# Hybrid layer: banded and strided attention, spatial gating, gated feed-forward

A Trainium2 kernel in Tile, and a series of changes to it. Each change is traced through the code, then its result is given.

The kernel runs in three parts: input projections with sample attention, prompt attention over eight heads, and an output projection with a gated feed-forward. Fp32 operands are split into a high and a low F32R part, so that two or three matmuls add up to one product in PSUM. The attention part lists 160 items, four strided and sixteen band items per head, and places each stage of an item, each `sgu_*` gating unit and each merge as an event of a step and a phase. The sorted events are issued under `tc.manual_schedule`, which keeps PE, DVE, Activation and Pool in that order, while DMAs on `sync` may move. The PSUM tags "s", "t" and "o" have two slots each, and a slot returns only after the last reader of its tile.

## The inputs

The reference program's inputs, by name, type and shape:

~~~text
x_prompt: float32 [1, 2048, 1024]
x_sample: float32 [8, 4, 1024]
cache_k_win: float32 [1, 8, 2048, 8, 64]
cache_v_win: float32 [1, 8, 2048, 8, 64]
norm1_g: float32 [1, 1024]
w_in: float32 [1, 1024, 2560]
sgu_ln_g: float32 [1, 512]
sgu_ln_b: float32 [1, 512]
sgu_w: float32 [1, 8, 128, 128]
sgu_b: float32 [1, 8, 128]
w_out: float32 [1, 1024, 1024]
norm2_g: float32 [1, 1024]
w_gate: float32 [1, 1024, 2816]
w_up: float32 [1, 1024, 2816]
w_down: float32 [1, 2816, 1024]
rel_bias: float32 [32, 8]
final_g: float32 [1024]
~~~

## The kernel

This version passes the check below. Parts that the changes do not touch are left out, as marked.

~~~python
import math
from contextlib import ExitStack
import numpy as np
import concourse.bass as bass
import concourse.tile as tile
from concourse import mybir
from concourse._compat import with_exitstack
from concourse.masks import make_identity
F32 = mybir.dt.float32
F32R = mybir.dt.float32r
AF = mybir.ActivationFunctionType
OP = mybir.AluOpType
AX = mybir.AxisListType
PSUM = bass.MemoryType.PSUM
DRAM = bass.MemoryType.DRAM
P = 128
T = 2048
NT = T // P
D = 1024
KD = D // P
H = 8
C = 64
DA = 512
FF = 2816
NF = FF // P
SB = 8
ST = 4
SR = SB * ST
WB = 2048
EPS = 1e-6
BIG = 3.0e38
SL = 352
def dap(t, offset, pattern):
    return bass.AP(tensor=t.tensor, offset=t.offset + offset, ap=pattern)
@with_exitstack
def hymba_step(ctx: ExitStack, tc: tile.TileContext, A: dict, O: dict):
    nc = tc.nc
    sync, act, dve, pool, pe = nc.sync, nc.scalar, nc.vector, nc.gpsimd, nc.tensor
    consts = ctx.enter_context(tc.tile_pool(name="consts", bufs=1))
    psum = ctx.enter_context(tc.tile_pool(name="psum", bufs=2, space=PSUM))
    dram = ctx.enter_context(tc.tile_pool(name="dram", bufs=1, space=DRAM))
    def ps_s():
        return psum.tile([P, 2, 512], F32, name="ps_s", tag="s", bufs=2)
    def ps_t():
        return psum.tile([P, 512], F32, name="ps_t", tag="t", bufs=2)
    def ps_o():
        return psum.tile([P, 512], F32, name="ps_o", tag="o", bufs=2)
    qk_d = dram.tile([2, 2, DA, T], F32, name="qk_d")
    v_d = dram.tile([T, H, 2, C], F32, name="v_d")
    cat_d = dram.tile([D, T], F32, name="cat_d")
    o_d = dram.tile([4, DA, T], F32, name="o_d")
    st_d = dram.tile([H, 2, T], F32, name="st_d")
    f_d = dram.tile([H, 2, T], F32, name="f_d")
    l12_d = dram.tile([H, 768], F32, name="l12_d")
    l3_d = dram.tile([H, 256], F32, name="l3_d")
    b12_d = dram.tile([H, P, 640], F32, name="b12_d")
    b3_d = dram.tile([H, P, P], F32, name="b3_d")
    x1_d = dram.tile([T, D], F32, name="x1_d")
    x1s_d = dram.tile([SR, D], F32, name="x1s_d")
    cs_d = dram.tile([SR, D], F32, name="cs_d")
    zs_d = dram.tile([3, SR, DA], F32, name="zs_d")
    ident = consts.tile([P, P], F32, name="ident")
    make_identity(nc, ident)
    g1c = consts.tile([P, KD], F32, name="g1c")
    sync.dma_start(g1c, A["norm1_c"])
    bias_s = consts.tile([P, 3, 1, ST * H], F32, name="bias_s")
    cats = consts.tile([P, KD, 2 * SR], F32R, name="cats")
    def rstd_of(ss, n, rows, width, pl):
        v = pl.tile([P, width], F32, name="rs_v", tag="rs_v", bufs=4)
        r = pl.tile([P, width], F32, name="rs_r", tag="rs_r", bufs=4)
        dve.tensor_scalar(v[:rows], ss, 1.0 / n, EPS, op0=OP.mult, op1=OP.add)
        act.activation(r[:rows], v[:rows], AF.Sqrt)
        dve.reciprocal(r[:rows], r[:rows])
        dve.scalar_tensor_tensor(v[:rows], v[:rows], r[:rows], r[:rows], op0=OP.mult, op1=OP.mult)
        dve.tensor_scalar(v[:rows], v[:rows], -0.5, 1.5, op0=OP.mult, op1=OP.add)
        dve.tensor_mul(r[:rows], r[:rows], v[:rows])
        return r
    def sumsq(junk, x, out):
        dve.scalar_tensor_tensor(junk, x, 1.0, x, op0=OP.mult, op1=OP.mult, accum_out=out)
    def split_sb(hi, lo, src, eng_hi=None):
        if eng_hi is None:
            act.activation(hi, src, AF.Copy)
        else:
            eng_hi.tensor_copy(hi, src)
        pool.tensor_sub(lo, src, hi.bitcast(F32))
    with ExitStack() as es:
        wp = es.enter_context(tc.tile_pool(name="wp", bufs=10))
        xp = es.enter_context(tc.tile_pool(name="xp", bufs=2))
        ep = es.enter_context(tc.tile_pool(name="ep", bufs=2))
        gp = es.enter_context(tc.tile_pool(name="gp", bufs=1))
        sattn = sample_attention(tc, nc, A, es.enter_context(tc.tile_pool(name="sp", bufs=1)), ps_t, zs_d, cs_d,
                                 bias_s, ident)
        wg_h = gp.tile([P, H, P], F32R, name="wg_h")
        wg_l = gp.tile([P, H, P], F32R, name="wg_l")
        wg_r = ep.tile([P, H, P], F32, name="wg_r", tag="hl", bufs=2)
        sync.dma_start(wg_r, A["sgu_wT"])
        cm = ep.tile([P, P], F32, name="cm", tag="zn", bufs=2)
# ... lines 98 to 100 left out
        sgb = gp.tile([P, H], F32, name="sgb")
        sync.dma_start(sgb, A["sgu_bT"])
        lng = gp.tile([P, DA], F32, name="lng")
        sync.dma_start(lng, dap(A["sgu_ln_g"], 0, [[0, P], [1, DA]]))
        lnb = gp.tile([P, DA], F32, name="lnb")
        sync.dma_start(lnb, dap(A["sgu_ln_b"], 0, [[0, P], [1, DA]]))
        wbd = gp.tile([SR, H, SR], F32, name="wbd")
        dve.memset(wbd, 0.0)
        sgbs = gp.tile([SR, H], F32, name="sgbs")
# ... lines 110 to 112 left out
        cms = gp.tile([SR, SR], F32, name="cms")
        sync.dma_start(cms, A["causal_s"])
        dve.tensor_mul(wbd, wbd, cms.unsqueeze(1).broadcast_to([SR, H, SR]))
        rstd = gp.tile([P, NT], F32, name="rstd")
        rstdn = gp.tile([P, NT], F32, name="rstdn")
        ss = gp.tile([P, NT], F32, name="ss")
        def norm1(tt):
            xn = ep.tile([P, D], F32, name="xn", tag="hl", bufs=2)
            sync.dma_start(xn, A["x_prompt"][tt * P:(tt + 1) * P, :])
            sumsq(xn, xn, ss[:, tt:tt + 1])
            r = rstd_of(ss[:, tt:tt + 1], D, P, 1, ep)
            dve.tensor_copy(rstd[:, tt:tt + 1], r)
            dve.tensor_scalar(rstdn[:, tt:tt + 1], r, -0.125, None, op0=OP.mult)
        rstds = gp.tile([2 * SR, 2], F32, name="rstds")
        xs = gp.tile([P, KD, 2, SR], F32R, name="xs")
        def sample_inputs():
            xns = ep.tile([2 * SR, D], F32, name="xns", tag="hl", bufs=2)
            sync.dma_start(xns[0:SR], A["x_sample"])
            sync.dma_start(xns[SR:2 * SR], A["x_sample"])
            sss = gp.tile([2 * SR, 1], F32, name="sss")
# ... lines 133 to 136 left out
            xsr = ep.tile([P, KD, SR], F32, name="xsr", tag="hl", bufs=2)
# ... lines 138 to 142 left out
        def raw():
            return wp.tile([P, 512], F32, name="raw", tag="raw", bufs=2)
        xT = {}
        def load_x(g):
            xh = xp.tile([P, KD, 512], F32R, name="xh", tag="xh")
            xl = xp.tile([P, KD, 512], F32R, name="xl", tag="xl")
            xT[g] = (xh, xl)
            for k in range(KD):
                x_ = raw()
                sync.dma_start(x_, A["x_promptT"][k * P:(k + 1) * P, g * 512:(g + 1) * 512])
                dve.tensor_scalar(x_, x_, g1c[:, k:k + 1], None, op0=OP.mult)
                split_sb(xh[:, k, :], xl[:, k, :], x_)
                yield
        def load_w(col, k):
            wh = wp.tile([P, 512], F32R, name="wh", tag="wh")
            wl = wp.tile([P, 512], F32R, name="wl", tag="wl")
            w_ = raw()
            sync.dma_start(w_, A["w_in"][k * P:(k + 1) * P, col:col + 512])
            split_sb(wh, wl, w_)
            return wh, wl
        def put_T(which, zn, tt):
# ... lines 164 to 166 left out
            thl = ep.tile([P, 2, 4, P], F32R, name="thl", tag="hl", bufs=2)
# ... lines 168 to 173 left out
        def layer_norm(dst, src, rows):
            st = ep.tile([P, 6], F32, name="bn", tag="bn", bufs=2)
            mv = ep.tile([P, 2], F32, name="mv", tag="mv", bufs=2)
            dve.bn_stats(st[:rows], src)
            dve.bn_aggr(mv[:rows], st[:rows])
            r = rstd_of(mv[:rows, 1:2], 1.0, rows, 1, ep)
            dve.tensor_scalar(dst, src, mv[:rows, 0:1], r[:rows], op0=OP.subtract, op1=OP.mult)
            pool.tensor_mul(dst, dst, lng[:rows])
            pool.tensor_add(dst, dst, lnb[:rows])
        vnh, vnl, un = {}, {}, {}
        def evac(kind, ps, tt):
            g, j = tt // 4, tt % 4
            sc = rstdn if kind == "q" else rstd
            if kind == "u":
                dve.scalar_tensor_tensor(un[g][:, j, :], ps, sc[:, tt:tt + 1], un[g][:, j, :], op0=OP.mult, op1=OP.mult)
                if j == 3:
                    store_gated(g)
                return
            zn = ep.tile([P, DA], F32, name="zn", tag="zn", bufs=2)
            act.activation(zn, ps, AF.Copy, scale=sc[:, tt:tt + 1])
            rows = slice(tt * P, (tt + 1) * P)
            if kind == "q":
                put_T(0, zn, tt)
            elif kind == "k":
                sync.dma_start(O["kp"][rows, :], zn)
                put_T(1, zn, tt)
            elif kind == "v":
                sync.dma_start(O["vp"][rows, :], zn)
                vv = ep.tile([P, H, 2, C], F32R, name="vv", tag="hl", bufs=2)
# ... lines 203 to 206 left out
            elif kind == "g":
                if j == 0:
                    vnh[g] = gp.tile([P, 4, DA], F32R, name="vnh", tag="vnh", bufs=1)
                    vnl[g] = gp.tile([P, 4, DA], F32R, name="vnl", tag="vnl", bufs=1)
# ... lines 211 to 214 left out
        def gates(g):
            un[g] = gp.tile([P, 4, DA], F32, name="un", tag="un", bufs=2)
            u4 = un[g].rearrange("p n (g c) -> p n g c", g=H)
            for gg in range(H):
                pg = ps_o()
                c0 = gg * C
                for i, (w_, v_) in enumerate(((wg_h, vnh[g]), (wg_h, vnl[g]), (wg_l, vnh[g]))):
                    pe.matmul(pg[:, 0:256].rearrange("p (n c) -> p n c", n=4), w_[:, gg, :], v_[:, :, c0:c0 + C],
                              start=(i == 0), stop=(i == 2))
                dve.tensor_scalar(u4[:, :, gg, :], pg[:, 0:256].rearrange("p (n c) -> p n c", n=4),
                                  sgb[:, gg:gg + 1], None, op0=OP.add)
        def store_gated(g):
            for ct in range(4):
                pt = ps_t()
                for n in range(4):
                    pe.transpose(pt[:, n * P:(n + 1) * P], un[g][:, n, ct * P:(ct + 1) * P], ident)
                so = ep.tile([P, 512], F32, name="so", tag="so", bufs=1)
                act.activation(so, pt, AF.Copy)
                sync.dma_start(cat_d[DA + ct * P:DA + (ct + 1) * P, g * 512:(g + 1) * 512], so)
        vns = gp.tile([SR, DA], F32, name="vns")
        def evac_s(kind, ps):
            sc = rstds[:, 1:2] if kind == "q" else rstds[:, 0:1]
            tmp = ep.tile([SR, DA], F32, name="zt", tag="so", bufs=1)
            act.activation(tmp, ps[SR:2 * SR, :], AF.Copy, scale=sc[SR:2 * SR])
            zn = ep.tile([SR, DA], F32, name="zs", tag="zn", bufs=2)
            dve.scalar_tensor_tensor(zn, ps[0:SR, :], sc[0:SR], tmp, op0=OP.mult, op1=OP.add)
            if kind in "qkv":
                i = "qkv".index(kind)
                sync.dma_start(zs_d[i], zn)
                if kind != "q":
                    o = O["ks"] if kind == "k" else O["vs"]
                    sync.dma_start(dap(o, (WB - ST) * DA, [[WB * DA, SB], [DA, ST], [1, DA]]), zn)
            elif kind == "g":
                layer_norm(vns, zn, SR)
                sync.dma_start(O["sv"], vns)
            else:
                pg = ps_o()
                for gg in range(H):
# ... lines 253 to 259 left out
        def tables():
            rb = gp.tile([33, H], F32, name="rb")
            dve.memset(rb, 1.0)
            sync.dma_start(rb[0:32, :], A["rel_bias"])
            oh12 = ep.tile([33, 768], F32, name="oh12", tag="hl", bufs=2)
# ... lines 265 to 268 left out
            l12 = ep.tile([H, 768], F32, name="l12", tag="hl", bufs=2)
# ... lines 270 to 272 left out
            oh3 = ep.tile([33, 256], F32, name="oh3", tag="zn", bufs=2)
# ... lines 274 to 276 left out
            l3 = ep.tile([H, 256], F32, name="l3", tag="zn", bufs=2)
# ... lines 278 to 281 left out
            for a in range(3):
                ohs = ep.tile([33, ST, P], F32, name="ohs", tag="zn", bufs=2)
# ... lines 284 to 288 left out
        COL = {"q": 0, "k": DA, "v": 2 * DA, "u": 3 * DA, "g": 4 * DA}
# ... lines 290 to 300 left out
        for half in range(2):
            for kind in "qkvgu":
                begin = half == 0 and kind == "q"
                if begin:
                    w = []
                    load = load_x(0)
                    for k in range(KD):
                        w.append(load_w(COL[kind], k))
                        next(load)
                    for tt in range(4):
                        norm1(tt)
                    sample_inputs()
                else:
                    w = [load_w(COL[kind], k) for k in range(KD)]
                for g in (2 * half, 2 * half + 1):
                    if g not in xT:
                        for _ in load_x(g):
                            pass
                        for j in range(4):
                            norm1(g * 4 + j)
                    if begin and g == 0:
                        ps = first(w)
                        for j in range(4):
                            evac(kind, ps[j // 2][:, j % 2, :], j)
                        continue
                    xh, xl = xT[g]
                    for j2 in range(2):
                        ps = ps_s()
                        for a in range(2):
                            j = 2 * j2 + a
                            js = slice(j * P, (j + 1) * P)
                            for k in range(KD):
# ... lines 333 to 335 left out
                                pe.matmul(ps[:, a, :], xl[:, k, js], wh, start=False, stop=(k == KD - 1))
                            evac(kind, ps[:, a, :], g * 4 + j)
                            if half == 1:
                                for _ in range(5):
                                    next(sattn, None)
                if half == 0:
                    ps = ps_o()
                    for k in range(KD):
                        for i in range(2):
                            pe.matmul(ps[0:2 * SR, :], xs[:, k].rearrange("p a b -> p (a b)"), w[k][i],
                                      start=(k == 0 and i == 0), stop=(k == KD - 1 and i == 1))
                    evac_s(kind, ps)
            if half == 0:
                tables()
        for _ in sattn:
            pass
    with ExitStack() as es:
        hp_ = es.enter_context(tc.tile_pool(name="heads", bufs=1))
        ap_ = es.enter_context(tc.tile_pool(name="attn", bufs=2))
        def load_head(h):
            d = {}
            rows = slice(h * C, (h + 1) * C)
            for nm, w_, parts in (("qh", 0, (0, 0)), ("ql", 0, (1, 1)), ("k", 1, (0, 1))):
                t_ = hp_.tile([P, T], F32R, name=nm, tag="qk", bufs=6)
# ... lines 360 to 362 left out
            vb = hp_.tile([P, NT, 2 * C], F32R, name="vb", tag="v", bufs=3)
            sync.dma_start(vb.bitcast(F32), dap(v_d, h * 2 * C, [[H * 2 * C, P], [P * H * 2 * C, NT], [1, 2 * C]]))
            vp = hp_.tile([P, NT, 2 * C], F32R, name="vp", tag="v", bufs=3)
            sync.dma_start(vp.bitcast(F32), dap(v_d, h * 2 * C, [[NT * H * 2 * C, P], [H * 2 * C, NT], [1, 2 * C]]))
            b12 = hp_.tile([P, 640], F32, name="b12", tag="b12", bufs=2)
            sync.dma_start(b12, b12_d[h])
            b3 = hp_.tile([P, P], F32, name="b3", tag="b3", bufs=2)
# ... lines 370 to 372 left out
        def band_scores(it):
# ... lines 374 to 377 left out
            s = ps_s().rearrange("p a b -> p (a b)")
            n1 = 3 if nk == 5 else nk
            c0 = 512 - n1 * P
            segs = [(c0, 512, k0 * P)]
# ... lines 382 to 387 left out
            e = ap_.tile([P, 640], F32, name="e", tag="e", bufs=4)
# ... lines 389 to 391 left out
        def band_exp(it):
            e, st, n, w = it["e"], it["st"], it["n"], it["w"]
            act.activation(e[:, 0:w], e[:, 0:w], AF.Exp, bias=st[:, 0, n:n + 1], scale=-1.0,
                           accum_out=st[:, 1, n:n + 1])
        def band_turn(it):
            n, e, k0, nk, grp = it["n"], it["e"], it["k0"], it["nk"], it["grp"]
            G, j = n // 4, n % 4
            if j == 0:
                grp["ph"] = ap_.tile([P, 20, P], F32R, name="ph", tag="ph", bufs=2)
                grp["pl"] = ap_.tile([P, 20, P], F32R, name="pl", tag="pl", bufs=2)
# ... lines 402 to 414 left out
        def low_parts(it):
            for lo, p, hi in it["lo"]:
                dve.tensor_sub(lo, p, hi.bitcast(F32))
        def band_values(it, part):
            grp, d, G = it["grp"], it["d"], it["n"] // 4
            if part == 0:
                grp["o"] = ps_o()
            o = grp["o"]
            order = [i for i in (4, 3, 5, 2, 6, 1, 7, 0) if 4 * G - 4 + i >= 0]
            L = len(order)
            for x in range(part * L // 3, (part + 1) * L // 3):
                i = order[x]
                j0, j1 = max(0, i - 4), min(3, i)
                for z, pp in ((0, "ph"), (1, "pl")):
                    pe.matmul(o[:, j0 * P:(j1 + 1) * P].rearrange("p (a b) -> p a b", b=P), d["vb"][:, 4 * G - 4 + i, :],
                              grp[pp][:, 16 - 4 * i + 5 * j0:16 - 4 * i + 5 * j1 + 1:5, :],
                              start=(x == 0 and z == 0), stop=(x == L - 1 and z == 1))
        def band_out(it):
            G, h = it["n"] // 4, it["h"]
            ob = ap_.tile([P, 512], F32, name="ob", tag="ob", bufs=2)
            act.activation(ob, it["grp"]["o"], AF.Copy)
            sync.dma_start(dap(o_d, h * C * T + G * 512, [[DA * T, 2], [T, C], [1, 512]]), ob)
        def strided_scores(it):
            d, st, r4 = it["d"], it["st"], it["n"]
            s = ps_s()[:, 0, :]
            e = ap_.tile([P, 4, P], F32, name="e3", tag="e3", bufs=4)
            for a in range(4):
                qs = bass.ds(r4 * 4 + a, P, step=NT)
                pe.matmul(s[:, a * P:(a + 1) * P], d["qh"][:, qs], d["k"][:, qs], start=True, stop=False)
                pe.matmul(s[:, a * P:(a + 1) * P], d["ql"][:, qs], d["k"][:, qs], start=False, stop=True)
# ... lines 445 to 450 left out
        def strided_exp(it):
            act.activation(it["e"], it["e"], AF.Exp, scale=-1.0)
        def strided_turn(it):
            pt = ps_t()
            for a in range(4):
                pe.transpose(pt[:, a * P:(a + 1) * P], it["e"][:, a, :], ident)
            eh = ap_.tile([P, 512], F32R, name="eh", tag="eh", bufs=2)
            el = ap_.tile([P, 512], F32R, name="el", tag="el", bufs=2)
            act.activation(eh, pt, AF.Copy)
            it.update(eh=eh, el=el, lo=[(el, pt, eh)])
        def strided_low(it):
            low_parts(it)
            r4 = it["n"]
            dve.reduce_sum(it["st"][:, 3, r4 * 4:r4 * 4 + 4], it["e"], axis=AX.X)
        def strided_values(it):
            d, r4 = it["d"], it["n"]
            it["o"] = o = ps_o()
            for a in range(4):
                sl = slice(a * P, (a + 1) * P)
                pe.matmul(o[:, sl], d["vp"][:, r4 * 4 + a, :], it["eh"][:, sl], start=True, stop=False)
                pe.matmul(o[:, sl], d["vp"][:, r4 * 4 + a, :], it["el"][:, sl], start=False, stop=True)
        def strided_out(it):
            r4, grp, h = it["n"], it["grp"], it["h"]
            if r4 == 0:
                grp["o3"] = ap_.tile([P, P, NT], F32, name="o3", tag="o3", bufs=1)
            rs = slice(r4 * 4, r4 * 4 + 4)
            act.activation(grp["o3"][:, :, rs].rearrange("p i r -> p r i"),
                           it["o"].rearrange("p (r i) -> p r i", r=4), AF.Copy)
            if r4 == 3:
                sync.dma_start(dap(o_d, (2 * DA + h * C) * T, [[DA * T, 2], [T, C], [1, T]]),
                               grp["o3"].rearrange("p i r -> p (i r)"))
        s12 = {}
        def stats(h, st):
            pt = ps_t()
            pe.transpose(pt[0:32, 0:P], st[:, 0:2, :].rearrange("p a b -> p (a b)"), ident)
            sc = ap_.tile([32, P], F32, name="sc", tag="sc")
            dve.tensor_copy(sc, pt[0:32, 0:P])
            sync.dma_start(dap(st_d, h * 2 * T, [[P, 32], [1, P]]), sc)
            s12[h] = ap_.tile([P, 2, NT], F32, name="s12", tag="s12")
            sync.dma_start(s12[h], dap(st_d, h * 2 * T, [[NT, P], [T, 2], [1, NT]]))
        def weights_a(h, st):
            f = ap_.tile([P, 3, NT], F32, name="f", tag="f")
            dve.tensor_tensor(f[:, 2, :], s12[h][:, 0, :], st[:, 2, :], op=OP.min)
            dve.tensor_sub(f[:, 0, :], f[:, 2, :], s12[h][:, 0, :])
            dve.tensor_sub(f[:, 1, :], f[:, 2, :], st[:, 2, :])
            act.activation(f[:, 0:2, :], f[:, 0:2, :], AF.Exp)
            return f
        def weights_b(h, st, f):
            m = f[:, 2, :]
            dd = ap_.tile([P, 2, NT], F32, name="dd", tag="dd")
            dve.tensor_mul(dd[:, 0, :], f[:, 0, :], s12[h][:, 1, :])
            dve.tensor_mul(dd[:, 1, :], f[:, 1, :], st[:, 3, :])
            dve.tensor_add(m, dd[:, 0, :], dd[:, 1, :])
            dve.reciprocal(m, m)
            dve.tensor_mul(f[:, 0:2, :], f[:, 0:2, :], m.unsqueeze(1).broadcast_to([P, 2, NT]))
            sync.dma_start(dap(f_d, h * 2 * T, [[NT, P], [T, 2], [1, NT]]), f[:, 0:2, :])
        def merge(row, n, h0, engines):
            m = 256
            for ch in range(T // m):
                eng = engines[ch % len(engines)]
                t0 = ch * m
                x = ap_.tile([P, 4, m], F32, name="mx", tag="mx", bufs=2)[0:n]
                sync.dma_start(x, dap(o_d, row * T + t0, [[T, n], [DA * T, 4], [1, m]]))
                ff = ap_.tile([P, 2, m], F32, name="mf", tag="mf", bufs=1)[0:n]
                for e in range(n // C):
                    sync.dma_start(ff[e * C:(e + 1) * C], dap(f_d, (h0 + e) * 2 * T + t0, [[0, C], [T, 2], [1, m]]))
                eng.tensor_add(x[:, 0, :], x[:, 0, :], x[:, 1, :])
                eng.tensor_add(x[:, 2, :], x[:, 2, :], x[:, 3, :])
                eng.tensor_mul(x[:, 0, :], x[:, 0, :], ff[:, 0, :])
                eng.tensor_mul(x[:, 2, :], x[:, 2, :], ff[:, 1, :])
                eng.tensor_add(x[:, 0, :], x[:, 0, :], x[:, 2, :])
                sync.dma_start(cat_d[row:row + n, t0:t0 + m], x[:, 0, :])
        sgu = {}
        def sgu_weights(half):
            wh = ap_.tile([P, 4, 512], F32R, name="swh", tag="swh", bufs=1)
            wl = ap_.tile([P, 4, 512], F32R, name="swl", tag="swl", bufs=1)
            for k in range(4):
                w_ = ap_.tile([P, 512], F32, name="sr", tag="sr", bufs=2)
                sync.dma_start(w_, A["w_out"][DA + k * P:DA + (k + 1) * P, half * 512:(half + 1) * 512])
                act.activation(wh[:, k, :], w_, AF.Copy)
                pool.tensor_sub(wl[:, k, :], w_, wh[:, k, :].bitcast(F32))
            sgu["w"] = (wh, wl)
        def sgu_load(u):
            half, tt = u // NT, u % NT
            w_ = ap_.tile([P, 4, P], F32, name="sc_r", tag="sr", bufs=2)
            sync.dma_start(w_, cat_d[DA:D, tt * P:(tt + 1) * P].rearrange("(k p) t -> p k t", p=P))
            ch = ap_.tile([P, 4, P], F32R, name="sch", tag="sch", bufs=2)
            cl = ap_.tile([P, 4, P], F32R, name="scl", tag="scl", bufs=2)
            pool.tensor_copy(ch, w_)
            pool.tensor_sub(cl, w_, ch.bitcast(F32))
            x = ap_.tile([P, 512], F32, name="sx", tag="sx", bufs=2)
            sync.dma_start(x, A["x_prompt"][tt * P:(tt + 1) * P, half * 512:(half + 1) * 512])
            sgu[u] = dict(ch=ch, cl=cl, x=x)
        def sgu_part(u, part):
            s = sgu[u]
            if part == 0:
                s["o"] = ps_o()
            wh, wl = sgu["w"]
            k = part
            pe.matmul(s["o"], s["ch"][:, k, :], wh[:, k, :], start=(k == 0), stop=False)
            pe.matmul(s["o"], s["ch"][:, k, :], wl[:, k, :], start=False, stop=False)
            pe.matmul(s["o"], s["cl"][:, k, :], wh[:, k, :], start=False, stop=(k == 3))
        def sgu_out(u):
            half, tt = u // NT, u % NT
            s = sgu.pop(u)
            dve.tensor_add(s["x"], s["x"], s["o"])
            sync.dma_start(x1_d[tt * P:(tt + 1) * P, half * 512:(half + 1) * 512], s["x"])
        def sgu_sample(half):
            hs = slice(half * 512, (half + 1) * 512)
            if half == 0:
                pt = ps_t()
                for a in range(2):
                    catn = ap_.tile([SR, 512], F32, name="catn", tag="sxc", bufs=1)
                    sync.dma_start(catn, cs_d[:, a * 512:(a + 1) * 512])
                    for k in range(4):
                        pe.transpose(pt[:, (a * 4 + k) * SR:(a * 4 + k + 1) * SR], catn[:, k * P:(k + 1) * P],
                                     ident[0:SR, 0:SR])
                pt3 = pt[:, 0:KD * SR].rearrange("p (k t) -> p k t", k=KD)
                act.activation(cats[:, :, 0:SR], pt3, AF.Copy)
                dve.tensor_sub(cats[:, :, SR:2 * SR], pt3, cats[:, :, 0:SR].bitcast(F32))
            x = ap_.tile([SR, 512], F32, name="sxs", tag="sxs", bufs=1)
            sync.dma_start(x, A["x_sample"][:, hs])
            ps = ps_t()
            for k in range(4):
                for z in range(2):
                    pe.matmul(ps[0:2 * SR], cats[:, 4 + k, :], sgu["w"][z][:, k, :], start=(k == 0 and z == 0),
                              stop=(k == 3 and z == 1))
            dve.tensor_add(x, x, ps[0:SR])
            tmp = ap_.tile([SR, 512], F32, name="sxt", tag="sxc", bufs=1)
            act.activation(tmp, ps[SR:2 * SR], AF.Copy)
            dve.tensor_add(x, x, tmp)
            sync.dma_start(x1s_d[:, hs], x)
        items = []
        for h in range(H):
            grp = {}
            for r4 in range(4):
                items.append(dict(kind="s", h=h, n=r4, grp=grp))
            for n in range(NT):
                if n % 4 == 0:
                    grp = {}
                items.append(dict(kind="b", h=h, n=n, grp=grp))
        PH = {k: i for i, k in enumerate(("early", "exp", "low", "scores", "turn", "values", "out", "misc"))}
        events = []
        def at(step, phase, fn, *args):
            events.append((step, PH[phase], len(events), fn, args))
        heads, sts, fs = {}, {}, {}
        def begin(h):
            heads[h] = load_head(h)
            sts[h] = ap_.tile([P, 4, NT], F32, name="st", tag="st", bufs=3)
        def scores(it):
            it.update(d=heads[it["h"]], st=sts[it["h"]])
            (strided_scores if it["kind"] == "s" else band_scores)(it)
        free_v = 0
        for x, it in enumerate(items):
            h, n = it["h"], it["n"]
            if x == 0:
                at(-1, "misc", begin, 0)
                at(-1, "misc", begin, 1)
            elif it["kind"] == "b" and n == 6 and 1 <= h < H - 1:
                at(x, "misc", begin, h + 1)
            at(x, "scores", scores, it)
            if it["kind"] == "s":
                at(x + 2, "exp", strided_exp, it)
                at(x + 3, "turn", strided_turn, it)
                at(x + 4, "low", strided_low, it)
                at(x + 4, "values", strided_values, it)
                at(x + 5, "out", strided_out, it)
            else:
                at(x + 1, "exp", band_exp, it)
                at(x + 2, "turn", band_turn, it)
                at(x + 3, "low", low_parts, it)
                if n % 4 == 3:
                    for part in range(3):
                        at(x + 3 + part, "values", band_values, it, part)
                    at(x + 6, "early", band_out, it)
                if n == NT - 1:
                    at(x + 3, "misc", lambda h=h: stats(h, sts[h]))
                    at(x + 8, "misc", lambda h=h: fs.update({h: weights_a(h, sts[h])}))
                    at(x + 9, "misc", lambda h=h: weights_b(h, sts[h], fs[h]))
                    if h % 2 == 1 and h < H - 2:
                        at(x + 10, "misc", merge, (h - 1) * C, P, h - 1, [pool])
                    elif h >= H - 2:
                        at(x + 10, "misc", merge, h * C, C, h, [pool] if h == H - 2 else [dve, pool, dve, dve])
        x, u = 3, 0
        last = len(items) + 4
        at(-1, "misc", sgu_weights, 0)
        at(2, "scores", sgu_sample, 0)
        NB = 28
        spots = [x for x, it in enumerate(items) if it["kind"] == "b" and it["n"] % 4 == 3]
        x0 = 0
        for u in range(2 * NT):
            if u == NT:
                at(x0 + 5, "misc", sgu_weights, 1)
                at(x0 + 8, "scores", sgu_sample, 1)
            if u >= NB:
                x0 = last + u - NB
                steps = (1, 1, 1, 1, 2)
            else:
                x0 = spots[u]
                steps = (4, 4, 4, 4, 5) if items[x0]["n"] == NT - 1 else (5, 6, 6, 7, 8)
            at(x0, "misc", sgu_load, u)
            for part in range(4):
                at(x0 + steps[part], "values", sgu_part, u, part)
            at(x0 + steps[4], "early", sgu_out, u)
        ctx.enter_context(tc.manual_schedule(engines={mybir.EngineType.PE, mybir.EngineType.DVE, mybir.EngineType.Activation,
                                                      mybir.EngineType.Pool}))
        for _, _, _, fn, args in sorted(events, key=lambda v: v[:3]):
            fn(*args)
    with ExitStack() as es:
        fw = es.enter_context(tc.tile_pool(name="fw", bufs=2, reuse_waits="tile"))
        fx = es.enter_context(tc.tile_pool(name="fx", bufs=2, reuse_waits="tile"))
        fc = es.enter_context(tc.tile_pool(name="fc", bufs=1, reuse_waits="tile"))
        TB = 8 * P + SR
        FC = 2
        def fraw():
            return fw.tile([P, 1024], F32, name="fr", tag="fr", bufs=2)
        def wtile(tag, bufs):
            return (fw.tile([P, 1024], F32R, name=tag + "h", tag=tag + "h", bufs=bufs),
                    fw.tile([P, 1024], F32R, name=tag + "l", tag=tag + "l", bufs=bufs))
        pieces = [(src, dst, b, q) for src, dst in (("cache_k", "ks"), ("cache_v", "vs")) for b in range(SB) for q in range(8)]
        def roll(ins, n):
            with tc.issue_after(ins.ins):
                for src, dst, b, q in pieces[:n]:
                    r0, r1 = q * 256, min((q + 1) * 256, WB - ST)
                    sync.dma_start(O[dst][b, r0:r1, :], A[src][b, ST + r0:ST + r1, :])
            del pieces[:n]
        clock = [0]
        due, seq = {}, []
        def later(n, fn, *args):
            due[clock[0] + n, len(seq)] = (fn, args)
            seq.append(0)
        def tick():
            clock[0] += 1
            while due and min(due)[0] <= clock[0]:
                fn, args = due.pop(min(due))
                fn(*args)
# ... lines 687 to 697 left out
        def load_down(f):
            dh, dl = wtile("d", 2)
            w_ = fraw()
            ins = sync.dma_start(w_, A["w_down"][f * P:(f + 1) * P, :])
            roll(ins, 1)
            split_sb(dh, dl, w_, eng_hi=dve)
            return dh, dl
        class Block:
            pass
        def block(b0, b1):
            B = Block()
            B.b0, B.nt = b0, b1 - b0
            B.lastb = b1 == NT
            B.rows = [P] * B.nt + ([SR] if B.lastb else [])
            B.acc = {}
            B.wo = {}
            B.cat = {}
            return B
        def load_acc(B, i):
            if B.rows[i] == P:
                B.acc[i] = fc.tile([P, D], F32, name="acc%d" % i, tag="acc%d" % i)
                t0 = (B.b0 + i) * P
                sync.dma_start(B.acc[i], x1_d[t0:t0 + P, :])
            else:
                B.acc[i] = fc.tile([2 * SR, D], F32, name="accs", tag="accs")
                dve.memset(B.acc[i][SR:2 * SR], 0.0)
                sync.dma_start(B.acc[i][0:SR], x1s_d)
        def load_wo(B, half):
            for k2 in range(2):
                wh, wl = wtile("g", 4)
                w_ = fraw()
                sync.dma_start(w_.rearrange("p (a c) -> p a c", a=2),
                               A["w_out"][k2 * 2 * P:(k2 + 1) * 2 * P, half * 512:(half + 1) * 512].rearrange("(a p) c -> p a c", p=P))
                split_sb(wh, wl, w_)
                for a in range(2):
                    B.wo[half, 2 * k2 + a] = (wh[:, a * 512:(a + 1) * 512], wl[:, a * 512:(a + 1) * 512])
        def load_cat(B, i):
            ch = fx.tile([P, 2, 4, P], F32R, name="ch", tag="hh", bufs=3)
            cl = fx.tile([P, 2, 4, P], F32R, name="cl", tag="hl", bufs=3)
# ... lines 737 to 743 left out
        def out_unit(B, i, half):
# ... lines 745 to 755 left out
            else:
                for k in range(4):
                    for z in range(2):
                        pe.matmul(ps[0:2 * SR], cats[:, k, :], B.wo[half, k][z], start=(k == 0 and z == 0),
                                  stop=(k == 3 and z == 1))
                tmp = fx.tile([SR, 512], F32, name="tmp", tag="sg", bufs=2)
                act.activation(tmp, ps[SR:2 * SR, :], AF.Copy)
                dve.tensor_add(B.acc[i][0:SR, hs], B.acc[i][0:SR, hs], ps[0:SR])
                dve.tensor_add(B.acc[i][0:SR, hs], B.acc[i][0:SR, hs], tmp)
            if half == 1:
                later(1, norm2_a, B, i)
        def rms_a(B, i):
            n = B.rows[i]
            xn = fx.tile([P, D], F32, name="xn2", tag="xn2", bufs=2)
            s1 = fx.tile([P, 3], F32, name="s1", tag="s1", bufs=4)
            act.activation(xn[:n], B.acc[i][:n], AF.Square, accum_out=s1[:n, 0:1])
            return xn, s1
        def rms_b(s1, n):
            dve.tensor_scalar(s1[:n, 1:2], s1[:n, 0:1], 1.0 / D, EPS, op0=OP.mult, op1=OP.add)
            act.activation(s1[:n, 2:3], s1[:n, 1:2], AF.Sqrt)
        def rms_c(s1, n):
            v, r = s1[:n, 1:2], s1[:n, 2:3]
            dve.reciprocal(r, r)
            dve.scalar_tensor_tensor(v, v, r, r, op0=OP.mult, op1=OP.mult)
            dve.tensor_scalar(v, v, -0.5, 1.5, op0=OP.mult, op1=OP.add)
            dve.tensor_mul(r, r, v)
            return r
        def norm2_a(B, i):
            n = B.rows[i]
            xn, s1 = rms_a(B, i)
            rms_b(s1, n)
            later(1, norm2_b, B, i, xn, s1)
        def norm2_b(B, i, xn, s1):
            n = B.rows[i]
            r = rms_c(s1, n)
            dve.scalar_tensor_tensor(xn[:n], B.acc[i][:n], r, B.g2[:n], op0=OP.mult, op1=OP.mult)
            later(1, norm2_c, B, i, xn)
# ... lines 793 to 803 left out
        def gate_unit(B, f, a, b):
# ... lines 805 to 807 left out
            ps = ps_s()
            for q_, (wh, wl) in enumerate(((gh, gl), (uh, ul))):
                for k in range(KD):
                    if k % 4 == 0:
# ... lines 812 to 816 left out
            sg = fx.tile([P, 512], F32, name="sg", tag="sg", bufs=2)
# ... lines 818 to 823 left out
        def down_unit(B, wd, i):
            tick()
            nr = P if B.rows[i] == P else 2 * SR
            for half in range(2):
                cs = slice(half * 512, (half + 1) * 512)
                ps = ps_o()
                for z in range(FC):
                    dh, dl = wd[z]
                    hh, hl, hs_ = B.h[z]
                    if B.rows[i] == P:
                        ts = slice(i * P, (i + 1) * P)
                        ops = ((hh[:, ts], dh), (hh[:, ts], dl), (hl[:, ts], dh))
                    else:
                        ops = ((hs_, dh), (hs_, dl))
                    for y, (l_, r_) in enumerate(ops):
                        pe.matmul(ps[0:nr], l_, r_[:, cs], start=(z == 0 and y == 0),
                                  stop=(z == FC - 1 and y == len(ops) - 1))
                dve.tensor_add(B.acc[i][0:nr, cs], B.acc[i][0:nr, cs], ps[0:nr])
        def final_a(B, i):
            n = B.rows[i]
            if n == SR:
                tm2 = fx.tile([SR, D], F32, name="tm2", tag="xn2", bufs=2)
                act.activation(tm2, B.acc[i][SR:2 * SR], AF.Copy)
                dve.tensor_add(B.acc[i][0:SR], B.acc[i][0:SR], tm2)
            y, s1 = rms_a(B, i)
            rms_b(s1, n)
            later(1, final_b, B, i, y, s1)
        def final_b(B, i, y, s1):
            n = B.rows[i]
            r = rms_c(s1, n)
            dve.scalar_tensor_tensor(y[:n], B.acc[i][:n], r, B.gf[:n], op0=OP.mult, op1=OP.mult)
            if n == P:
                t0 = (B.b0 + i) * P
                sync.dma_start(O["yp"][t0:t0 + P, :], y)
            else:
                sync.dma_start(O["ys"], y[0:SR])
        blocks = [block(0, 8), block(8, 16)]
        gates_ = {}
        def gains(B):
            B.g2 = fc.tile([P, D], F32, name="g2", tag="g2")
            sync.dma_start(B.g2, dap(A["norm2_g"], 0, [[0, P], [1, D]]))
            B.gf = fc.tile([P, D], F32, name="gf", tag="gf")
            sync.dma_start(B.gf, dap(A["final_g"], 0, [[0, P], [1, D]]))
# ... lines 867 to 873 left out
        for bi, B in enumerate(blocks):
            B.xh = fc.tile([P, KD, TB], F32R, name="xh2", tag="xh2")
            B.xl = fc.tile([P, KD, TB], F32R, name="xl2", tag="xl2")
# ... lines 877 to 885 left out
            load_gate(0)
            ncol = B.nt * P + (SR if B.lastb else 0)
            step = SL if B.lastb else 512
            slices = [(a, a + step) for a in range(0, ncol, step)]
            wd = {}
            for f in range(NF):
                if f % FC == 0:
                    B.h = []
                    for z in range(FC):
                        hh = fx.tile([P, 8 * P], F32R, name="hh", tag="hh", bufs=3)
                        hl = fx.tile([P, 8 * P], F32R, name="hl", tag="hl", bufs=3)
                        hs_ = fx.tile([P, 2 * SR], F32R, name="hs", tag="hs", bufs=4) if B.lastb else None
# ... lines 898 to 903 left out
                if f % FC == FC - 1:
                    end = f == NF - 1
                    nb = blocks[bi + 1] if end and bi + 1 < len(blocks) else None
                    if nb:
                        load_wo(nb, 0)
# ... lines 909 to 925 left out
def sample_attention(tc, nc, A, sp, ps_t, zs_d, cs_d, bias_s, ident):
    sync, act, dve, pool, pe = nc.sync, nc.scalar, nc.vector, nc.gpsimd, nc.tensor
    NFAR, NMID = 96, 96
    S = sp.tile([P, 3, SB, ST * H], F32, name="S_s")
    dve.memset(S, 0.0)
    def unit(src, zi, u, b, t, tag):
        xf = x = sp.tile([P, DA], F32, name=tag, tag="kv", bufs=3)
# ... lines 933 to 945 left out
    for b in range(SB):
        kn, nn = unit(A["cache_k"], 1, 2, b, 0, "kn")
        for t in range(ST):
            qb = sp.tile([P, DA], F32, name="qb", tag="qv", bufs=3)
            sync.dma_start(qb, dap(zs_d, (b * ST + t) * DA, [[0, P], [1, DA]]))
            for u in range(3):
                k, n = (kn, nn) if u == 2 else unit(A["cache_k"], 1, u, b, t, "ku")
                pr = sp.tile([P, DA], F32, name="pr", tag="pr", bufs=2)
# ... lines 954 to 957 left out
    z0 = sp.tile([P, 2, ST, 2, ST, H], F32R, name="z0", tag="z0", bufs=1)
    dve.memset(z0.bitcast(F32), 0.0)
    hm = sp.tile([2 * SR, H, C], F32, name="hm")
    sync.dma_start(hm.rearrange("p h c -> p (h c)"), A["headmask"])
    sel = sp.tile([2 * SR, ST], F32, name="sel")
    sync.dma_start(sel, A["sel"])
    for bg in range(2):
# ... lines 965 to 967 left out
        nm = sp.tile([P, 3], F32, name="nm", tag="nm", bufs=2)
        dve.tensor_reduce(nm[:, 0:1], pt[:, 0:3 * P], axis=AX.X, op=OP.max)
        dve.tensor_scalar(nm[:, 1:2], nm[:, 0:1], -1.0, None, op0=OP.mult)
        pp = sp.tile([P, 3 * P], F32, name="pp", tag="pp", bufs=1)
# ... lines 972 to 977 left out
        pT = sp.tile([P, 3, 4, ST, H], F32, name="pT", tag="pT", bufs=1)
        act.activation(pT.rearrange("p u b t h -> p (u b t h)"), pt[:, 0:3 * P], AF.Copy)
        for bi in range(4):
# ... lines 981 to 986 left out
            z1 = sp.tile([P, 2, ST * H], F32R, name="z1", tag="z1", bufs=1)
# ... lines 988 to 992 left out
            for u, t in [(2, 0)] + [(u, t) for u in range(2) for t in range(ST)]:
                vr, n = unit(A["cache_v"], 2, u, b, t, "vu")
                vl = sp.tile([P, DA], F32R, name="vl", tag="pr", bufs=2)
                vh = sp.tile([P, DA], F32R, name="vh", tag="qv", bufs=3)
# ... lines 997 to 1004 left out
            om = sp.tile([2 * SR, DA], F32, name="om", tag="pr", bufs=2)
# ... lines 1006 to 1008 left out
            ao = sp.tile([ST, DA], F32, name="ao", tag="pr", bufs=2)
# ... lines 1010 to 1012 left out
def _bucket(dist):
    me = 16
    df = np.maximum(dist, 1).astype(np.float32)
    large = me + (np.log(df / np.float32(me)) / np.float32(math.log(2048 / me)) * np.float32(16)).astype(np.int32)
    return np.where(dist < me, dist, np.minimum(large, 31))
def _count(d, branches):
    n = np.zeros(d.shape, np.int64)
    for w, s in branches:
        n += (d >= 0) & (d <= w) & (d % s == 0)
    return n
def _onehot(d, branches):
    n = _count(d, branches)
    out = np.zeros((33,) + d.shape, np.float32)
    bk = _bucket(np.maximum(d, 0))
    for i in range(32):
        out[i] = (bk == i) & (n > 0)
    out[32] = np.where(n > 0, np.log(np.maximum(n, 1)), -1e30)
    return out
# ... lines 1031 to 1052 left out
_OUT = {"yp": (T, D), "ys": (SR, D), "kp": (T, DA), "vp": (T, DA), "ks": (SB, WB, DA), "vs": (SB, WB, DA),
# ... lines 1054 to 1079 left out
def kernel(**inputs):
# ... lines 1081 to 1084 left out
    for name, a in _arrays(inputs).items():
        arrays[f"in_{name}_dram"] = a
        A[name] = nc.dram_tensor(f"in_{name}_dram", a.shape, mybir.dt.from_np(a.dtype), kind="ExternalInput").ap()
    for name, shape in _OUT.items():
        O[name] = nc.dram_tensor(f"out_{name}_dram", shape, F32, kind="ExternalOutput").ap()
# ... lines 1090 to 1097 left out
~~~

## The check

Each version is built for the chip and then run in the instruction-level simulator with its race detector on. The run must end, and the outputs must be finite and agree with the reference within bounds. A version can fail by a data race (a PSUM bank conflict among them), a semaphore race, a deadlock, NaN or inf, wrong values, a read of memory that it has not written, or a refusal by the build. The simulator fills memory that was never written with NaN and refuses most reads of bytes that still belong to an earlier tile. Tile gives a tile its slot at its first write; tiles of one tag take their slots in the order in which the code first writes them, while other ready work may be reordered; a deadlock over slots is found when the kernel is built.

## Change 1, to the kernel above

~~~diff
--- before.py
+++ after.py
@@ -634,9 +634,9 @@
         x, u = 3, 0
         last = len(items) + 4
         at(-1, "misc", sgu_weights, 0)
-        at(2, "scores", sgu_sample, 0)
-        NB = 28
-        spots = [x for x, it in enumerate(items) if it["kind"] == "b" and it["n"] % 4 == 3]
+        at(2, "misc", sgu_sample, 0)
+        NB = 24
+        spots = [x for x, it in enumerate(items) if it["kind"] == "b" and it["n"] in (3, 7, 11)]
         x0 = 0
         for u in range(2 * NT):
             if u == NT:
~~~

The change limits gating units to bands 3, 7 and 11 of each head, leaves eight to the tail, and moves the first `sgu_sample` to the "misc" phase. Two things are to be checked: whether every `sgu_part` of unit 15 runs before `sgu_weights(1)` replaces `sgu["w"]`, and whether the "o" tag's two slots suffice for `band_values`, `strided_values` and `sgu_part` in PE order.

`spots` now holds three items per head, so unit 15 is the first of head 5 and its `x0` is item 107, band 3. Its `steps` are `(5, 6, 6, 7, 8)`, which puts the four `sgu_part` calls in "values" of steps 112, 113, 113 and 114. At `u == NT`, `x0` is still 107, so `at(x0 + 5, "misc", sgu_weights, 1)` lands in step 112, behind "values". `sgu_part` reads `wh, wl = sgu["w"]` when it is called. Part 0 takes the half-0 weights; parts 1, 2 and 3 take the half-1 weights and add into the same output.

The "o" tag stays within two tiles. With S a head's first step, band 11 holds one from S+18 to `band_out` in S+21, its unit S+20 to S+23, band 15 S+22 to S+25, and the next `strided_values` starts in S+24. Nothing blocks.

`sgu_out(15)` therefore stores a mixed sum in `x1_d` rows 1920 to 2047, columns 0 to 511, and `yp` is wrong in those rows.

Verdict: it gives wrong values.

Result: the version gave wrong values.

~~~text
output 0 (1, 2048, 1024): relative error 2.482e-01 (under 2e-2 is asked for); farthest at (0, 2023, 511): 9.922667503356934 for -3.7987990379333496
output 1 (8, 4, 1024): relative error 1.137e-06 (under 2e-2 is asked for); farthest at (6, 3, 489): -0.768166720867157 for -0.7681512236595154
output 2 (1, 1, 2048, 8, 64): relative error 4.893e-07 (under 2e-2 is asked for); farthest at (0, 0, 809, 5, 15): 11.312630653381348 for 11.312618255615234
output 3 (1, 1, 2048, 8, 64): relative error 4.894e-07 (under 2e-2 is asked for); farthest at (0, 0, 761, 3, 47): -11.463006973266602 for -11.463020324707031
output 4 (1, 8, 2048, 8, 64): relative error 6.000e-08 (under 2e-2 is asked for); farthest at (0, 3, 2047, 2, 57): -8.756956100463867 for -8.756965637207031
[cut]
~~~

## Change 2, to the kernel above

~~~diff
--- before.py
+++ after.py
@@ -422,7 +422,7 @@
             o = grp["o"]
             order = [i for i in (4, 3, 5, 2, 6, 1, 7, 0) if 4 * G - 4 + i >= 0]
             L = len(order)
-            for x in range(part * L // 3, (part + 1) * L // 3):
+            for x in range(part * L // 4, (part + 1) * L // 4):
                 i = order[x]
                 j0, j1 = max(0, i - 4), min(3, i)
                 for z, pp in ((0, "ph"), (1, "pl")):
@@ -589,7 +589,7 @@
                 if n % 4 == 0:
                     grp = {}
                 items.append(dict(kind="b", h=h, n=n, grp=grp))
-        PH = {k: i for i, k in enumerate(("early", "exp", "low", "scores", "turn", "values", "out", "misc"))}
+        PH = {k: i for i, k in enumerate(("exp", "low", "scores", "turn", "values", "out", "misc"))}
         events = []
         def at(step, phase, fn, *args):
             events.append((step, PH[phase], len(events), fn, args))
@@ -620,9 +620,9 @@
                 at(x + 2, "turn", band_turn, it)
                 at(x + 3, "low", low_parts, it)
                 if n % 4 == 3:
-                    for part in range(3):
+                    for part in range(4):
                         at(x + 3 + part, "values", band_values, it, part)
-                    at(x + 6, "early", band_out, it)
+                    at(x + 7, "out", band_out, it)
                 if n == NT - 1:
                     at(x + 3, "misc", lambda h=h: stats(h, sts[h]))
                     at(x + 8, "misc", lambda h=h: fs.update({h: weights_a(h, sts[h])}))
@@ -634,24 +634,19 @@
         x, u = 3, 0
         last = len(items) + 4
         at(-1, "misc", sgu_weights, 0)
-        at(2, "scores", sgu_sample, 0)
-        NB = 28
+        at(2, "misc", sgu_sample, 0)
+        NB = 24
         spots = [x for x, it in enumerate(items) if it["kind"] == "b" and it["n"] % 4 == 3]
-        x0 = 0
         for u in range(2 * NT):
             if u == NT:
-                at(x0 + 5, "misc", sgu_weights, 1)
-                at(x0 + 8, "scores", sgu_sample, 1)
-            if u >= NB:
-                x0 = last + u - NB
-                steps = (1, 1, 1, 1, 2)
-            else:
-                x0 = spots[u]
-                steps = (4, 4, 4, 4, 5) if items[x0]["n"] == NT - 1 else (5, 6, 6, 7, 8)
+                at(x0 + 8, "misc", sgu_weights, 1)
+                at(x0 + 11, "misc", sgu_sample, 1)
+            tail = u >= NB
+            x0 = last + u - NB if tail else spots[u]
             at(x0, "misc", sgu_load, u)
             for part in range(4):
-                at(x0 + steps[part], "values", sgu_part, u, part)
-            at(x0 + steps[4], "early", sgu_out, u)
+                at(x0 + 1 if tail else x0 + 4 + part, "values", sgu_part, u, part)
+            at(x0 + 2 if tail else x0 + 8, "out", sgu_out, u)
         ctx.enter_context(tc.manual_schedule(engines={mybir.EngineType.PE, mybir.EngineType.DVE, mybir.EngineType.Activation,
                                                       mybir.EngineType.Pool}))
         for _, _, _, fn, args in sorted(events, key=lambda v: v[:3]):
~~~

The change splits `band_values` into four parts, drops the "early" phase, and re-times the `sgu_*` events. Two things are to be checked: whether `sgu_sample(1)` can get a `ps_t` slot without waiting on a `low_parts` that follows it on DVE, and whether `strided_values` after a head's last band can get an "o" slot without waiting on later PE matmuls.

Unit 15 sits on item 79, so `at(x0 + 11, "misc", sgu_sample, 1)` is step 90. "turn" of step 90 handles item 88, band 4, with five 128-column blocks; a `ps_t` tile has 512 columns, so both slots are taken until `low_parts` in step 91. `dve.tensor_add(x, x, ps[0:SR])` precedes that on DVE and needs the waiting matmul. That is a circle, but step 24 comes first.

Head 1 begins at step 20. Band 15 of head 0 is item 19: its four `band_values` parts run in steps 22 to 25 and `band_out` in 26. The gating unit on item 19 has `sgu_part` in steps 23 to 26 and `sgu_out` in 27. From step 23 these two tiles hold both "o" slots.

`strided_values` of item 20 asks for a third in step 24. The first slot returns only after the part in step 25, the other after the part in step 26. Both are PE matmuls behind the one that waits, and PE keeps event order, so it waits on itself.

Verdict: it deadlocks.

Result: the version deadlocked.

~~~text
DeadlockException: Deadlock detected!
Tile vb_6587 (needed by I-6588, InstDMACopy from kernel.py::364) is waiting for a slot of tag 'v' of pool 'heads' (bufs=3); all of that tag's slots are held by vb_5646, vb_5664, vp_5666.
Tile ps_o_6392 (needed by I-6393, InstMatmult from kernel.py::470) is waiting for a slot of tag 'o' of pool 'psum' (bufs=2); all of that tag's slots are held by ps_o_6320, ps_o_6366.
Tile sx_6627 (needed by I-6628, InstDMACopy from kernel.py::542) is waiting for a slot of tag 'sx' (without tag= or offset=, a tile's tag is its name) of pool 'attn' (bufs=2); all of that tag's slots are held by sx_6233, sx_6512.
Tile sc_r_6859 (needed by I-6860, InstDMACopy from kernel.py::536) is waiting for a slot of tag 'sr' of pool 'attn' (bufs=2); all of that tag's slots are held by sc_r_6621, sc_r_6738.
[cut]
~~~

## Change 3, to the kernel above

~~~diff
--- before.py
+++ after.py
@@ -634,24 +634,20 @@
         x, u = 3, 0
         last = len(items) + 4
         at(-1, "misc", sgu_weights, 0)
-        at(2, "scores", sgu_sample, 0)
-        NB = 28
-        spots = [x for x, it in enumerate(items) if it["kind"] == "b" and it["n"] % 4 == 3]
+        at(2, "misc", sgu_sample, 0)
+        NB = 24
+        spots = [x for x, it in enumerate(items) if it["kind"] == "b" and it["n"] in (3, 7, 11)]
         x0 = 0
         for u in range(2 * NT):
             if u == NT:
-                at(x0 + 5, "misc", sgu_weights, 1)
-                at(x0 + 8, "scores", sgu_sample, 1)
-            if u >= NB:
-                x0 = last + u - NB
-                steps = (1, 1, 1, 1, 2)
-            else:
-                x0 = spots[u]
-                steps = (4, 4, 4, 4, 5) if items[x0]["n"] == NT - 1 else (5, 6, 6, 7, 8)
+                at(x0 + 8, "misc", sgu_weights, 1)
+                at(x0 + 8, "misc", sgu_sample, 1)
+            tail = u >= NB
+            x0 = last + u - NB if tail else spots[u]
             at(x0, "misc", sgu_load, u)
             for part in range(4):
-                at(x0 + steps[part], "values", sgu_part, u, part)
-            at(x0 + steps[4], "early", sgu_out, u)
+                at(x0 + 1 if tail else x0 + (5, 6, 6, 7)[part], "values", sgu_part, u, part)
+            at(x0 + 2 if tail else x0 + 8, "early", sgu_out, u)
         ctx.enter_context(tc.manual_schedule(engines={mybir.EngineType.PE, mybir.EngineType.DVE, mybir.EngineType.Activation,
                                                       mybir.EngineType.Pool}))
         for _, _, _, fn, args in sorted(events, key=lambda v: v[:3]):
~~~

The change restricts gating units to bands 3, 7 and 11, gives them one step pattern, and moves both `sgu_sample` calls to "misc". Two things are to be checked: whether unit 15's last `sgu_part` precedes `sgu_weights(1)` replacing `sgu["w"]`, and whether `sgu_sample(1)` gets a `ps_t` slot without needing a `low_parts` placed after it on DVE.

With three spots per head, unit 15 has `x0` = 107, band 3 of head 5. Its `sgu_part` calls stand in steps 112, 113, 113 and 114, and `sgu_weights(1)` stands in "misc" of step 115. All four parts read `sgu["w"]` before it is replaced, so the first place holds.

`sgu_sample(1)` is in "misc" of step 115 too. "turn" of that step handles item 113, band 9. `order` with `j0, j1 = max(0, i - 4), min(3, i)` gives such a band five key tiles, 640 columns, as wide as `e`. Every printed `pe.transpose` writes a `ps_t` tile, and one has 512 columns, so item 113 occupies both "t" slots. `low_parts` of item 113, which reads them on DVE, is in step 116.

The matmul in `sgu_sample` needs a slot, hence that `low_parts`. On DVE `dve.tensor_add(x, x, ps[0:SR])` of step 115 stands in front of it and needs the matmul. PE waits for DVE and DVE for PE: the build finds a deadlock.

Verdict: it deadlocks.

Result: the version deadlocked.

~~~text
DeadlockException: Deadlock detected!
Tile qh_9898 (needed by I-9899, InstDMACopy from kernel.py::361) is waiting for a slot of tag 'qk' of pool 'heads' (bufs=6); all of that tag's slots are held by k_8564, k_9173, qh_8558, qh_9167, ql_8561, ql_9170.
Tile vb_9907 (needed by I-9908, InstDMACopy from kernel.py::364) is waiting for a slot of tag 'v' of pool 'heads' (bufs=3); all of that tag's slots are held by vb_8567, vb_9176, vp_9178.
Tile b12_9911 (needed by I-9912, InstDMACopy from kernel.py::368) is waiting for a slot of tag 'b12' (without tag= or offset=, a tile's tag is its name) of pool 'heads' (bufs=2); all of that tag's slots are held by b12_8571, b12_9180.
[cut]
~~~

## Change 4, to the kernel above

~~~diff
--- before.py
+++ after.py
@@ -422,7 +422,7 @@
             o = grp["o"]
             order = [i for i in (4, 3, 5, 2, 6, 1, 7, 0) if 4 * G - 4 + i >= 0]
             L = len(order)
-            for x in range(part * L // 3, (part + 1) * L // 3):
+            for x in range(part * L // 4, (part + 1) * L // 4):
                 i = order[x]
                 j0, j1 = max(0, i - 4), min(3, i)
                 for z, pp in ((0, "ph"), (1, "pl")):
@@ -511,7 +511,7 @@
                 t0 = ch * m
                 x = ap_.tile([P, 4, m], F32, name="mx", tag="mx", bufs=2)[0:n]
                 sync.dma_start(x, dap(o_d, row * T + t0, [[T, n], [DA * T, 4], [1, m]]))
-                ff = ap_.tile([P, 2, m], F32, name="mf", tag="mf", bufs=1)[0:n]
+                ff = ap_.tile([P, 2, m], F32, name="mf", tag="mf", bufs=2)[0:n]
                 for e in range(n // C):
                     sync.dma_start(ff[e * C:(e + 1) * C], dap(f_d, (h0 + e) * 2 * T + t0, [[0, C], [T, 2], [1, m]]))
                 eng.tensor_add(x[:, 0, :], x[:, 0, :], x[:, 1, :])
@@ -560,7 +560,7 @@
             if half == 0:
                 pt = ps_t()
                 for a in range(2):
-                    catn = ap_.tile([SR, 512], F32, name="catn", tag="sxc", bufs=1)
+                    catn = ap_.tile([SR, 512], F32, name="catn", tag="sx", bufs=2)
                     sync.dma_start(catn, cs_d[:, a * 512:(a + 1) * 512])
                     for k in range(4):
                         pe.transpose(pt[:, (a * 4 + k) * SR:(a * 4 + k + 1) * SR], catn[:, k * P:(k + 1) * P],
@@ -568,7 +568,7 @@
                 pt3 = pt[:, 0:KD * SR].rearrange("p (k t) -> p k t", k=KD)
                 act.activation(cats[:, :, 0:SR], pt3, AF.Copy)
                 dve.tensor_sub(cats[:, :, SR:2 * SR], pt3, cats[:, :, 0:SR].bitcast(F32))
-            x = ap_.tile([SR, 512], F32, name="sxs", tag="sxs", bufs=1)
+            x = ap_.tile([SR, 512], F32, name="sxs", tag="sx", bufs=2)
             sync.dma_start(x, A["x_sample"][:, hs])
             ps = ps_t()
             for k in range(4):
@@ -576,7 +576,7 @@
                     pe.matmul(ps[0:2 * SR], cats[:, 4 + k, :], sgu["w"][z][:, k, :], start=(k == 0 and z == 0),
                               stop=(k == 3 and z == 1))
             dve.tensor_add(x, x, ps[0:SR])
-            tmp = ap_.tile([SR, 512], F32, name="sxt", tag="sxc", bufs=1)
+            tmp = ap_.tile([SR, 512], F32, name="sxt", tag="sx", bufs=2)
             act.activation(tmp, ps[SR:2 * SR], AF.Copy)
             dve.tensor_add(x, x, tmp)
             sync.dma_start(x1s_d[:, hs], x)
@@ -589,7 +589,7 @@
                 if n % 4 == 0:
                     grp = {}
                 items.append(dict(kind="b", h=h, n=n, grp=grp))
-        PH = {k: i for i, k in enumerate(("early", "exp", "low", "scores", "turn", "values", "out", "misc"))}
+        PH = {k: i for i, k in enumerate(("exp", "low", "scores", "turn", "values", "out", "misc"))}
         events = []
         def at(step, phase, fn, *args):
             events.append((step, PH[phase], len(events), fn, args))
@@ -620,9 +620,9 @@
                 at(x + 2, "turn", band_turn, it)
                 at(x + 3, "low", low_parts, it)
                 if n % 4 == 3:
-                    for part in range(3):
+                    for part in range(4):
                         at(x + 3 + part, "values", band_values, it, part)
-                    at(x + 6, "early", band_out, it)
+                    at(x + 7, "out", band_out, it)
                 if n == NT - 1:
                     at(x + 3, "misc", lambda h=h: stats(h, sts[h]))
                     at(x + 8, "misc", lambda h=h: fs.update({h: weights_a(h, sts[h])}))
@@ -632,26 +632,20 @@
                     elif h >= H - 2:
                         at(x + 10, "misc", merge, h * C, C, h, [pool] if h == H - 2 else [dve, pool, dve, dve])
         x, u = 3, 0
-        last = len(items) + 4
+        last = len(items) + 3
         at(-1, "misc", sgu_weights, 0)
-        at(2, "scores", sgu_sample, 0)
-        NB = 28
+        at(2, "misc", sgu_sample, 0)
+        NB = 24
         spots = [x for x, it in enumerate(items) if it["kind"] == "b" and it["n"] % 4 == 3]
-        x0 = 0
         for u in range(2 * NT):
             if u == NT:
-                at(x0 + 5, "misc", sgu_weights, 1)
-                at(x0 + 8, "scores", sgu_sample, 1)
-            if u >= NB:
-                x0 = last + u - NB
-                steps = (1, 1, 1, 1, 2)
-            else:
-                x0 = spots[u]
-                steps = (4, 4, 4, 4, 5) if items[x0]["n"] == NT - 1 else (5, 6, 6, 7, 8)
-            at(x0, "misc", sgu_load, u)
+                at(x0 + 8, "misc", sgu_weights, 1)
+                at(x0 + 11, "misc", sgu_sample, 1)
+            x0 = spots[u] if u < NB else last + (u - NB)
+            at(x0 - 3, "misc", sgu_load, u)
             for part in range(4):
-                at(x0 + steps[part], "values", sgu_part, u, part)
-            at(x0 + steps[4], "early", sgu_out, u)
+                at(x0 + 4 + (part if u < NB else 0), "values", sgu_part, u, part)
+            at(x0 + 8 if u < NB else x0 + 5, "out", sgu_out, u)
         ctx.enter_context(tc.manual_schedule(engines={mybir.EngineType.PE, mybir.EngineType.DVE, mybir.EngineType.Activation,
                                                       mybir.EngineType.Pool}))
         for _, _, _, fn, args in sorted(events, key=lambda v: v[:3]):
~~~

The change splits `band_values` into four parts, drops "early", loads the gating units on band items three steps sooner, and puts the SBUF tiles of `sgu_sample` under tag "sx". Two things are to be checked: whether `strided_values` after a head's last band gets an "o" slot without needing later PE matmuls, and whether `sgu_sample(1)` gets its "sx" slots without needing an `sgu_out` that follows it on DVE.

Band 15 of head 0 is item 19. Its `band_values` parts now run in steps 22, 23, 24 and 25, and `band_out` in "out" of 26. The gating unit on item 19 has `sgu_part` in steps 23 to 26 and `sgu_out` in 27. Each holds one "o" slot from its first part, so both slots are taken once step 23 has run. `strided_values` of item 20, the first of head 1, calls `ps_o()` in step 24. The band's tile still needs its part of step 25 and the unit's tile those up to step 26. `tc.manual_schedule` keeps PE in event order, so neither can pass the waiting matmul, and the circle closes inside PE.

The "sx" tag holds a further circle. Units 16 and 17 load in steps 84 and 88 and leave with `sgu_out` in 95 and 99. `sgu_sample(1)` in step 90 needs an "sx" slot, while its `dve.tensor_add` blocks DVE ahead of those. Step 24 is met first, and the build deadlocks there.

Verdict: it deadlocks.

Result: the version deadlocked.

~~~text
DeadlockException: Deadlock detected!
Tile vb_6595 (needed by I-6596, InstDMACopy from kernel.py::364) is waiting for a slot of tag 'v' of pool 'heads' (bufs=3); all of that tag's slots are held by vb_5646, vb_5664, vp_5666.
Tile sch_6539 (needed by I-6541, InstTensorCopy from kernel.py::539) is waiting for a slot of tag 'sch' (without tag= or offset=, a tile's tag is its name) of pool 'attn' (bufs=2); all of that tag's slots are held by sch_6142, sch_6406.
Tile ps_o_6392 (needed by I-6393, InstMatmult from kernel.py::470) is waiting for a slot of tag 'o' of pool 'psum' (bufs=2); all of that tag's slots are held by ps_o_6320, ps_o_6366.
[cut]
~~~

## Change 5, to the kernel above

~~~diff
--- before.py
+++ after.py
@@ -640,18 +640,14 @@
         x0 = 0
         for u in range(2 * NT):
             if u == NT:
-                at(x0 + 5, "misc", sgu_weights, 1)
-                at(x0 + 8, "scores", sgu_sample, 1)
-            if u >= NB:
-                x0 = last + u - NB
-                steps = (1, 1, 1, 1, 2)
-            else:
-                x0 = spots[u]
-                steps = (4, 4, 4, 4, 5) if items[x0]["n"] == NT - 1 else (5, 6, 6, 7, 8)
+                at(x0 + 8, "misc", sgu_weights, 1)
+                at(x0 + 8, "misc", sgu_sample, 1)
+            tail = u >= NB
+            x0 = last + u - NB if tail else spots[u]
             at(x0, "misc", sgu_load, u)
             for part in range(4):
-                at(x0 + steps[part], "values", sgu_part, u, part)
-            at(x0 + steps[4], "early", sgu_out, u)
+                at(x0 + 1 if tail else x0 + (5, 6, 6, 7)[part], "values", sgu_part, u, part)
+            at(x0 + 2 if tail else x0 + 8, "early", sgu_out, u)
         ctx.enter_context(tc.manual_schedule(engines={mybir.EngineType.PE, mybir.EngineType.DVE, mybir.EngineType.Activation,
                                                       mybir.EngineType.Pool}))
         for _, _, _, fn, args in sorted(events, key=lambda v: v[:3]):
~~~

The change gives all non-tail gating units one step pattern, including those on a head's last band, and moves the second weight load and `sgu_sample` to "misc" eight steps on. Two things are to be checked: whether the "o" slots that `strided_values` and `sgu_part` need at head boundaries are freed without later PE work, and whether `sgu_sample(1)` finds a `ps_t` slot after that step's `band_turn`.

Call S a head's first step. Band 15 of the head in front is item S-1: `band_values` in S+2 to S+4, `band_out` in "early" of S+5. Its unit has `sgu_part` in S+4, S+5, S+5, S+6 and `sgu_out` in "early" of S+7; `strided_values` fills S+4 to S+7. The unit of band 11 left in "early" of S+3, so the first strided tile has a slot. The unit's first part waits for `band_out`, whose last matmul stands earlier in S+4. In S+5 and S+6 a strided tile waits for the `strided_out` of the one before, an Activation copy of finished matmuls; by "values" of S+7 `sgu_out` has returned the unit's slot. No release needs a matmul behind the waiter.

`sgu_sample(1)` is in step 79 + 8 = 87, after unit 15's last part in 86. "turn" of 87 handles item 85, band 1: two key tiles, 256 columns, one `ps_t` tile. Items 83 and 84 returned theirs in "low" of 87, ahead of "misc" on DVE. The second slot serves `ps`, and both places hold.

Verdict: it passes the check.

Result: the version passed the check.

## Change 6, on top of change 5

~~~diff
--- before.py
+++ after.py
@@ -634,20 +634,19 @@
         x, u = 3, 0
         last = len(items) + 4
         at(-1, "misc", sgu_weights, 0)
-        at(2, "scores", sgu_sample, 0)
-        NB = 28
+        at(2, "misc", sgu_sample, 0)
+        NB = 24
         spots = [x for x, it in enumerate(items) if it["kind"] == "b" and it["n"] % 4 == 3]
-        x0 = 0
         for u in range(2 * NT):
             if u == NT:
                 at(x0 + 8, "misc", sgu_weights, 1)
-                at(x0 + 8, "misc", sgu_sample, 1)
+                at(x0 + 11, "misc", sgu_sample, 1)
             tail = u >= NB
             x0 = last + u - NB if tail else spots[u]
             at(x0, "misc", sgu_load, u)
             for part in range(4):
-                at(x0 + 1 if tail else x0 + (5, 6, 6, 7)[part], "values", sgu_part, u, part)
-            at(x0 + 2 if tail else x0 + 8, "early", sgu_out, u)
+                at(x0 + 1 if tail else x0 + 4 + part, "values", sgu_part, u, part)
+            at(x0 + 2 if tail else x0 + 8, "out", sgu_out, u)
         ctx.enter_context(tc.manual_schedule(engines={mybir.EngineType.PE, mybir.EngineType.DVE, mybir.EngineType.Activation,
                                                       mybir.EngineType.Pool}))
         for _, _, _, fn, args in sorted(events, key=lambda v: v[:3]):
~~~

The change spreads each non-tail unit's `sgu_part` calls over four steps, moves `sgu_out` to "out", lengthens the tail, and re-times both `sgu_sample` calls. Two things are to be checked: whether `sgu_sample(1)` gets a `ps_t` slot without needing a `low_parts` that follows it on DVE, and whether the "o" slots at head boundaries are freed without PE matmuls queued behind the waiting `strided_values`.

Unit 15 still has `x0` = 79, so `sgu_sample(1)` moves to "misc" of step 90. "turn" of step 90 handles item 88, band 4 of head 4, the first with five key tiles: 640 columns against 512 in a `ps_t` tile, so it occupies both "t" slots. `low_parts` of item 88 reads them on DVE in step 91. `sgu_sample` calls `ps_t()` and its first matmul waits for one of those slots. On DVE, `dve.tensor_add(x, x, ps[0:SR])` of step 90 stands before that `low_parts` and waits for the matmul. Two slots, three tiles, and each engine waits for the other.

The "o" slots hold. At a head's first step S, `band_values` of band 15 still ends in S+4 and `band_out` is "early" in S+5. `strided_values` in S+4 waits only for that Activation copy, those in S+5 and S+6 for the `strided_out` in front, and the one in S+7 for that or for the unit's `sgu_out`, whose matmuls ended in S+6. The unit's parts in S+3 to S+6 block none of these.

The circle over "t" remains, and the build deadlocks at step 90.

Verdict: it deadlocks.

Result: the version deadlocked.

~~~text
DeadlockException: Deadlock detected!
Tile qh_9316 (needed by I-9317, InstDMACopy from kernel.py::361) is waiting for a slot of tag 'qk' of pool 'heads' (bufs=6); all of that tag's slots are held by k_7936, k_8674, qh_7930, qh_8668, ql_7933, ql_8671.
Tile b12_9329 (needed by I-9330, InstDMACopy from kernel.py::368) is waiting for a slot of tag 'b12' (without tag= or offset=, a tile's tag is its name) of pool 'heads' (bufs=2); all of that tag's slots are held by b12_7943, b12_8681.
Tile b3_10043 (needed by I-10044, InstDMACopy from kernel.py::370) is waiting for a slot of tag 'b3' (without tag= or offset=, a tile's tag is its name) of pool 'heads' (bufs=2); all of that tag's slots are held by b3_8683, b3_9331.
[cut]
~~~
